# A change to a kernel

A Trainium2 kernel in raw Bass. Each change is traced through the code before it is run; then its result is given, and at the end why.

## The inputs

From the reference program:

~~~python
D_MODEL = 1024
BATCH = 1
SEQ = 256
DEPTH = 2
DEC_BATCH = 1
DEC_SEQ = 64
PAST_LEN = 128
CHUNK = 64
WINDOW = 128
HEAD_DIM = 64
SWA_HEADS = 8
SWA_KV_HEADS = 2
FOX_HEADS = 8
D_FF = 2816
CONV_W = 3
ROPE_THETA = 10000.0
Q_BLOCK = 128
LN_EPS = 1e-5
NEG = -1e30
ALPHA = (2.0 * DEPTH) ** 0.25
BETA = (8.0 * DEPTH) ** -0.25
SWA_Q = SWA_HEADS * HEAD_DIM
SWA_KV = SWA_KV_HEADS * HEAD_DIM
FOX_W = FOX_HEADS * HEAD_DIM
SIZES = [SWA_Q, SWA_KV, SWA_KV, FOX_W, FOX_W, FOX_W, FOX_HEADS, D_MODEL, D_MODEL]
SPLIT_AT = [int(v) for v in np.cumsum(SIZES)[:-1]]
D_IN = int(sum(SIZES))
V_COLS = [(SWA_Q + SWA_KV, SWA_Q + 2 * SWA_KV), (SWA_Q + 2 * SWA_KV + 2 * FOX_W, SWA_Q + 2 * SWA_KV + 3 * FOX_W)]
SCALE = HEAD_DIM ** -0.5
kernel_name = 'hybrid_swa_sink_fox_convffn_stream_step'
_drawn_inputs = setup_inputs
def setup_inputs(seed: int = 0) -> dict:
    key = jax.random.key(seed)
    ks = jax.random.split(key, 32)
    f32 = jnp.float32
    nrm = lambda k, shape, s: jax.random.normal(k, shape, f32) * s
    swa_rows = min(WINDOW, PAST_LEN)
    col_scale = jnp.ones((D_IN,), f32)
    for lo, hi in V_COLS:
        col_scale = col_scale.at[lo:hi].set(BETA)
    return {
        'x_prompt': nrm(ks[0], (BATCH, SEQ, D_MODEL), 1.0),
        'x_sample': nrm(ks[1], (DEC_BATCH, DEC_SEQ, D_MODEL), 1.0),
        'cache_swa_k': nrm(ks[2], (DEPTH, DEC_BATCH, swa_rows, SWA_KV_HEADS, HEAD_DIM), 1.0),
        'cache_swa_v': nrm(ks[3], (DEPTH, DEC_BATCH, swa_rows, SWA_KV_HEADS, HEAD_DIM), 1.0),
        'cache_fox_k': nrm(ks[4], (DEPTH, DEC_BATCH, PAST_LEN, FOX_HEADS, HEAD_DIM), 1.0),
        'cache_fox_v': nrm(ks[5], (DEPTH, DEC_BATCH, PAST_LEN, FOX_HEADS, HEAD_DIM), 1.0),
        'cache_fox_logf': jax.nn.log_sigmoid(1.0 + nrm(ks[6], (DEPTH, DEC_BATCH, PAST_LEN, FOX_HEADS), 1.0)),
        'state_conv': nrm(ks[7], (DEPTH, DEC_BATCH, CONV_W - 1, D_FF), 1.0),
        'w_in': nrm(ks[8], (DEPTH, D_MODEL, D_IN), D_MODEL ** -0.5) * col_scale,
        'b_f': 1.0 + nrm(ks[9], (DEPTH, FOX_HEADS), 0.1),
        'attn_sink': nrm(ks[10], (DEPTH, SWA_HEADS), 0.1),
        'w_pa': nrm(ks[11], (DEPTH, SWA_Q, D_MODEL), SWA_Q ** -0.5),
        'w_pb': nrm(ks[12], (DEPTH, FOX_W, D_MODEL), FOX_W ** -0.5),
        'w_o': nrm(ks[13], (DEPTH, D_MODEL, D_MODEL), D_MODEL ** -0.5) * BETA,
        'ln1_g': 1.0 + nrm(ks[14], (DEPTH, D_MODEL), 0.02),
        'ln1_b': nrm(ks[15], (DEPTH, D_MODEL), 0.02),
        'w_gate': nrm(ks[16], (DEPTH, D_MODEL, D_FF), D_MODEL ** -0.5),
        'w_up': nrm(ks[17], (DEPTH, D_MODEL, D_FF), D_MODEL ** -0.5) * BETA,
        'conv_w': nrm(ks[18], (DEPTH, CONV_W, D_FF), CONV_W ** -0.5),
        'conv_b': nrm(ks[19], (DEPTH, D_FF), 0.01),
        'w_down': nrm(ks[20], (DEPTH, D_FF, D_MODEL), D_FF ** -0.5) * BETA,
        'ln2_g': 1.0 + nrm(ks[21], (DEPTH, D_MODEL), 0.02),
        'ln2_b': nrm(ks[22], (DEPTH, D_MODEL), 0.02),
    }
def setup_inputs(seed=0):
    import zlib
    import numpy as np
    out = dict(_drawn_inputs(seed))
    spreads = {}
    factors = {'cache_fox_k': 4.098,
     'cache_fox_v': 2.743,
     'cache_fox_logf': 8.0,
     'state_conv': 3.173,
     'attn_sink': 64.0,
     'conv_b': 35.562}
    for name, (base, spread) in spreads.items():
        noise = np.random.default_rng([zlib.crc32(name.encode()), seed]).standard_normal(out[name].shape)
        drawn = base * np.exp(spread * noise) if base else spread * noise
        out[name] = __import__('jax').numpy.asarray(drawn.astype(out[name].dtype))
    for name, factor in factors.items():
        out[name] = (out[name] * factor).astype(out[name].dtype)
    return out
~~~

## The kernel

This version passes the check below. Parts that the changes do not touch are left out, as marked.

~~~python
from contextlib import ExitStack
import numpy as np
import concourse.bass as bass
from concourse import mybir
P = 128
F32, F32R, BF16 = mybir.dt.float32, mybir.dt.float32r, mybir.dt.bfloat16
ALU = mybir.AluOpType
ACT = mybir.ActivationFunctionType
AX = mybir.AxisListType
DM, TP, TS, DEPTH, PAST = 1024, 256, 64, 2, 128
HD, DFF, CONV = 64, 2816, 3
CHUNK = 64
# ... lines 13 to 15 left out
PART = (256 + 64) // 4
NEG = -1e30
THETA = 10000.0
TOK = TP + TS
KC = DM // P
FT = DFF // P
KEYS = TOK + PAST
KV = 10
NH = 8
PAIRS = 8
# ... lines 26 to 36 left out
SLOTS = 4
# ... lines 38 to 67 left out
for _u in UNITS:
    if _u is None:
        continue
    if _u[0] == "pab":
        TILES += [("pa", _u[1]), ("pb", _u[1])]
# ... lines 73 to 79 stand in the diff
    kind, i = tile
    return AT[("pab", i)] if kind in ("pa", "pb") else AT[("down", i, 2)] if kind == "down" else AT[tile]
SCHEDULE = {}
def at_unit(u, *step):
    SCHEDULE.setdefault(u, []).append(step)
KEY_TILES = [0, 2, 3, 4, 5]
TOP = -1
at_unit(TOP, "cache", 0)
at_unit(TOP, "cache", 1)
at_unit(TOP, "params", 0)
at_unit(3, "forget", 0)
at_unit(6, "logf", 0)
# ... lines 92 to 103 stand in the diff
    at_unit(_a, "soften", _p)
    at_unit(_a + 2, "turn", _p)
    at_unit(_a + 3, "values", _p)
for _k in range(2):
    at_unit(10 + 3 * _k, "sums", _k)
at_unit(AT[("pab", 2)], "root", 0)
at_unit(AT[("down", 0, 2)], "root", 1)
at_unit(AT[("wo", 1)], "shift", 0)
# ... lines 112 to 120 left out
for _u in range(TOP, NU):
    for _s, _i in SCHEDULE.get(_u, []):
# ... lines 123 to 128 left out
        USES += [(k, _i) for k in {"logf": (), "rope": (), "sums": (), "root": (), "soften": (), "scores": ("s2", "s0", "s1"), "turn": ("t0", "t1", "t2"),
# ... lines 130 to 132 left out
while len(USES) % 4:
    USES.append(None)
USE = {u: n for n, u in enumerate(USES) if u}
# ... lines 136 to 141 stand in the diff
    f = np.zeros((P, CF_ALL), np.float32)
    f[:, CF_ID:CF_ID + P] = np.eye(P)
# ... lines 144 to 146 left out
    pos = np.concatenate([np.arange(TP), PAST + np.arange(TS)]).astype(np.float32)
# ... lines 148 to 154 left out
    back = 2 * CHUNK
# ... lines 156 to 162 left out
def build(nc, A, O):
    (y_prompt, y_sample, p_swa_k, p_swa_v, p_fox_k, p_fox_v, p_logf, p_conv,
     s_swa_k, s_swa_v, s_fox_k, s_fox_v, s_logf, s_conv) = O
    with ExitStack() as ctx:
        def sb(name, shape, dt=F32):
            return ctx.enter_context(nc.sbuf_tensor(name, shape, dt))
        def sem(name):
            return ctx.enter_context(nc.semaphore(name))
# ... lines 171 to 185 left out
        kT = within("kT", 3 * PAIRS * TOK, [P, 5, KEYS])
        kv = within("kv", 3 * PAIRS * TOK + 5 * KEYS, [P, 3, KV * P])
# ... lines 188 to 205 left out
        logf = sb("logf", [NH, TOK])
# ... lines 207 to 211 left out
        logf_t = sb("logf_t", [P, 3, NH])
        stage = sb("stage", [P, 2, TP + P])
# ... lines 214 to 220 left out
        rden = sb("rden", [P, PAIRS, 5])
        EXT = TOK + 4
# ... lines 223 to 228 stand in the diff
        swapped = probs[:, 1, :].rearrange("p (k t) -> p k t", t=TOK)
        vectors = probs[:].rearrange("p a b -> p (a b)").rearrange("p (k t) -> p k t", t=TOK)
# ... lines 231 to 241 left out
        g_halves = conv[:].rearrange("p a b -> p (a b)")[:, 0:DM // 2]
        b_halves = a_ext[:].rearrange("p a b -> p (a b)")[:, 0:DM // 2]
# ... lines 244 to 246 left out
        id32 = cf[:, CF_ID:CF_ID + P]
        mean_w = cf[:, CF_MEAN:CF_MEAN + P]
# ... lines 249 to 254 stand in the diff
        tables_in, forget_in = sem("tables_in"), sem("forget_in")
        matrices_in = sem("matrices_in")
# ... lines 257 to 262 left out
        copied = sem("copied")
        a_gated, b_gated = sem("a_gated"), sem("b_gated")
        spare_done = sem("spare_done")
        cache_turned, logf_turned = sem("cache_turned"), sem("logf_turned")
# ... lines 267 to 270 left out
        z_ready, log_ready, logf_ready, f_ready = sem("z_ready"), sem("log_ready"), sem("logf_ready"), sem("f_ready")
        roped = sem("roped")
        kv_turned, keys_turned = sem("kv_turned"), sem("keys_turned")
# ... lines 274 to 288 left out
        tail_copied, tails_turned = sem("tail_copied"), sem("tails_turned")
# ... lines 290 to 294 left out
        rows_free = sem("rows_free")
        kv_stored, logf_stored, conv_stored, stored = (sem("kv_stored"), sem("logf_stored"), sem("conv_stored"),
# ... lines 297 to 299 left out
        gate_pass = sem("gate_pass")
        def n(l, k, per):
            return l * per + k
        def unit_n(l, u):
# ... lines 304 to 318 stand in the diff
                    "o": (o_split, n(l, i + 1, PAIRS) + 1), "shift": (shift_ready, n(l, i + 1, 2)),
                    "mean": (mean_copied, n(l, i + 1, 2)), "part": (mean_squared, n(l, i + 1, 2)),
                    "square": (var_ready, n(l, i + 1, 2))}[kind]
        def tile_released(l, tile):
            kind, i = tile
# ... lines 324 to 329 stand in the diff
        landed_at = []
        for u in range(NU):
# ... lines 332 to 335 left out
        COLUMNS = slice(P, P + 3)
        Y_PARTS = [(0, 0), (1, 0), (2, 0), (2, 1), (0, 1), (1, 1)]
        Y_BANKS = [bank[6], bank[7], bank[0], bank[1], bank[2], bank[3]]
        Y_SAMPLE, Y_PROMPT = [2, 3], [0, 1, 4, 5]
        def y_half(k):
            half = Y_PARTS[k][1]
            return slice(half * DM // 2, (half + 1) * DM // 2)
        def y_place(k):
            return y_rows[:, Y_PARTS[k][0], y_half(k)]
# ... lines 345 to 352 stand in the diff
            kind, _, c = UNITS[u]
            return (DOWN_CHUNKS[c][1] - DOWN_CHUNKS[c][0] if kind == "down" else KC) * P
        def small_inputs(queue, l):
            def load(dst, src):
                queue.dma_start(dst, src).then_inc(inputs_in[l], 16)
# ... lines 358 to 370 left out
        def _(sp):
            def columns(w, l, c0, width=P):
                return w[l].rearrange("(c p) e -> p c e", p=P)[:, :, c0:c0 + width]
            def x_quarter(q):
                cols = slice(q * DM // 4, (q + 1) * DM // 4)
                sp.dma_start(xin[:, 0:2, cols],
                             A["x_prompt"][0].rearrange("(t p) d -> p t d", p=P)[:, :, cols]).then_inc(x_in[q], 16)
                sp.dma_start(xin[0:TS, 2, cols], A["x_sample"][0][:, cols]).then_inc(x_in[q], 16)
            sp.dma_start(id32, A["const_f"][:, CF_ID:CF_ID + P]).then_inc(matrices_in, 16)
            x_quarter(0)
            x_quarter(1)
            for half in range(2):
                part = slice(half * KC // 2, (half + 1) * KC // 2)
                sp.dma_start(raw[:, 0, :].rearrange("p (c e) -> p c e", e=P)[:, part, :],
                             columns(A["w_in"], 0, C_KA)[:, part, :]).then_inc(first_in[half], 16)
# ... lines 386 to 391 stand in the diff
            for l in range(DEPTH):
                for u in range(NU):
                    if u == AHEAD and l > 0:
                        sp.wait_ge(o_split, n(l, 1, PAIRS))
                        sp.sem_inc(gate_pass, 1)
# ... lines 397 to 402 stand in the diff
                    slot = u % SLOTS
                    sp.wait_ge(lo_made, unit_n(l, u + 1))
                    sp.sem_inc(gate_pass, 1)
                    flat = raw[:, slot, :]
                    dst = flat.rearrange("p (c e) -> p c e", e=P)
                    if kind == "qa":
                        for g in range(2):
                            sp.dma_start(dst[:, :, g * HD:(g + 1) * HD],
                                         columns(A["w_in"], l, C_QA + (i + 4 * g) * HD, HD)).then_inc(landed[slot], 16)
                    elif kind == "pab":
# ... lines 413 to 416 left out
                        sp.dma_start(dst[:, 4:8, :], columns(A["w_pb"], l, i * P)).then_inc(landed[slot], 16)
# ... lines 418 to 421 left out
                    else:
# ... lines 423 to 426 left out
                        sp.dma_start(dst, columns(A[w], l, c0 + i * P)).then_inc(landed[slot], 16)
            for n_done, k in enumerate(Y_PROMPT):
                t = Y_PARTS[k][0]
                sp.wait_ge(y_done, n_done + 1)
                sp.dma_start(y_prompt[0, t * P:(t + 1) * P, y_half(k)], y_place(k)).then_inc(y_stored, 16)
            sp.wait_ge(y_stored, 96)
        @block.gpsimd
        def _(pool):
            def passed(wait_sem, value):
                pool.wait_ge(wait_sem, value)
                pool.sem_inc(gate_pass, 1)
# ... lines 438 to 440 left out
            for l in range(DEPTH):
                pool.dma_start(w_f[:, l, :, :], A["w_in"][l].rearrange("(c p) e -> p c e", p=P)[:, :, C_F:C_F + NH])\
# ... lines 443 to 445 left out
            nc.gpsimd.tensor_copy(cb[:], cb_wide).then_inc(masks_ready, 1)
            for l in range(DEPTH):
# ... lines 448 to 456 stand in the diff
                        pool.dma_start(dst_p[l, 0].rearrange("t h d -> t (h d)"), kv[:, 1, cols]).then_inc(kv_stored, 16)
                        pool.dma_start(dst_s[l, 0, keep:PAST].rearrange("t h d -> t (h d)"),
                                       kv[0:TS, 2, cols]).then_inc(kv_stored, 16)
                    else:
                        pool.dma_start(dst_p[l, 0].rearrange("(t p) h d -> p t (h d)", p=P),
                                       kv[:, 0:2, cols]).then_inc(kv_stored, 16)
                        pool.dma_start(dst_s[l, 0].rearrange("t h d -> t (h d)"),
                                       kv[0:TS, 2, cols]).then_inc(kv_stored, 16)
                def spread_forget(p):
                    out, at = bias[:, p % 2, :], 2 * (p - 4)
                    for hd in range(2):
                        pool.dma_start(out[:, 3 * P * hd:3 * P * (hd + 1)],
                                       f_rows[l, at + hd:at + hd + 1, 0:3 * P].to_broadcast([P, 3 * P])).then_inc(bias_in[p % 2], 16)
                        pool.dma_start(out[hd * TS:(hd + 1) * TS, 6 * P:],
                                       f_rows[l, at + hd:at + hd + 1, 3 * P:].to_broadcast([TS, TS + PAST])).then_inc(bias_in[p % 2], 16)
                def hide(p):
                    out = bias[:, p % 2, :]
                    pool.wait_ge(bias_in[p % 2], 64 * n(l, (p - 4) // 2 + 1, 2))
                    for hd in range(2):
                        part = out[:, 3 * P * hd:3 * P * (hd + 1)]
# ... lines 477 to 482 stand in the diff
                spread_forget(4)
                spread_forget(5)
                hide(4)
                hide(5)
                for p in (6, 7):
# ... lines 488 to 494 stand in the diff
                store_kv(p_swa_k, s_swa_k, 0, 1, True)
                store_kv(p_fox_k, s_fox_k, 2, 4, False)
                passed(tails_turned, n(l, 1, 1))
# ... lines 498 to 500 left out
                passed(logf_stored, 32 * n(l, 1, 1))
                passed(conv_stored, 32 * n(l, 1, 1))
                pool.sem_inc(rows_free, 1)
# ... lines 504 to 512 left out
            pool.wait_ge(kv_stored, 16 * STORES_KV * DEPTH)
            pool.wait_ge(logf_stored, 32 * DEPTH)
            pool.wait_ge(conv_stored, 32 * DEPTH)
            pool.wait_ge(stored, 32 * DEPTH)
        @block.tensor
        def _(pe):
            def claim(l, key):
                at = USE[key]
                back = at - 4
                while back >= 0 and USES[back] is None:
                    back -= 4
                if back >= 0:
                    pe.wait_ge(*released(l, USES[back]))
                elif l > 0:
                    last = len(USES) - 4 + at
                    while USES[last] is None:
                        last -= 4
                    pe.wait_ge(*released(l - 1, USES[last]))
                else:
                    for copied_by in x_copied:
                        pe.wait_ge(copied_by, KC // 2)
                return bank[4 + at % 4]
# ... lines 535 to 539 left out
            def products(out, slot, n_chunks, hi, lo, k0, begin, end, ready=None, c0=0):
                for c in range(n_chunks):
# ... lines 542 to 546 left out
                    mm = pe.matmul(out, wl, hi[:, k0 + c, :], start=False, stop=end and c == n_chunks - 1)
                return mm
            def group(l, u0, count):
# ... lines 550 to 552 left out
                for c in range(KC):
# ... lines 554 to 559 left out
                    for k, out in enumerate(outs):
                        mm = pe.matmul(out, w_hi[:, (u0 + k) % SLOTS, c, :], act_lo[:, c, :], start=False,
                                       stop=c == KC - 1)
                        if c == KC - 1:
                            mm.then_inc(unit_used, 1)
            def unit(l, u):
# ... lines 566 to 574 left out
                if kind == "pab":
                    for part, k0 in (("pa", 0), ("pb", 4)):
                        out = claim_tile(l, (part, i))
                        mm = products(out[:, 0:TOK], slot, 4, o_hi, o_lo, k0, True, True, ready, c0=k0)
                elif kind == "down":
                    k0, k1 = DOWN_CHUNKS[c]
                    out = claim_tile(l, ("down", i)) if c == 0 else bank[TILE[("down", i)] % 4]
                    mm = products(out[:, 0:TOK], slot, k1 - k0, h_hi, h_lo, k0, c == 0, c == 2, ready)
                else:
                    out = claim_tile(l, (kind, i))
                    mm = products(out[:, 0:TOK], slot, KC, act_hi, act_lo, 0, True, True, ready)
                mm.then_inc(unit_used, credit(u))
            def done(mm):
                mm.then_inc(spare_done, 1)
            def turned(out, src):
                rows, cols = src.shape
                if cols == P:
                    return pe.transpose(out, src, id32[0:rows, 0:rows])
                return pe.matmul(out, src, id32[0:rows, 0:rows], start=True, stop=True)
            def settled():
                pe.sem_inc(gate_pass, 1)
            def step(l, kind, i):
# ... lines 597 to 602 left out
                elif kind == "cache" and i == 0:
                    pe.wait_ge(inputs_in[l], 16 * LANDED_INPUTS)
                    b = claim(l, ("cache", 0))
                    for t in range(4):
                        mm = turned(b[:, t * P:(t + 1) * P], kcache[:, (t + 1) * P:(t + 2) * P])
                    done(mm)
                elif kind == "cache":
                    b = claim(l, ("cache", 1))
                    turned(b[:, 0:P], kcache[:, 0:P])
                    done(turned(b[0:NH, P:2 * P], lf_cache[:]))
                elif kind == "forget":
                    pe.wait_ge(forget_in, 16 * DEPTH)
                    b = claim(l, ("forget", 0))
                    settled()
                    for c in range(KC):
                        g = c % 4
# ... lines 619 to 632 stand in the diff
                            spread_rstd(l, 0)
                        step(l, "kv", t)
                elif kind == "kv":
                    b = claim(l, ("kv", i))
                    if i == 0:
                        pe.wait_ge(roped, n(l, 1, 5))
# ... lines 639 to 645 stand in the diff
                elif kind == "scores":
                    scores(l, i)
                elif kind == "turn":
                    pe.wait_ge(probs_ready, n(l, i + 1, PAIRS))
                    pr = probs[:, i % 2, :]
                    for hd in range(2):
                        b = claim(l, (f"t{hd}", i))
                        for k in range(3):
                            c0 = 3 * P * hd + k * P
                            mm = turned(b[:, k * P:(k + 1) * P], pr[:, c0:c0 + P])
# ... lines 656 to 667 left out
                elif kind == "norm":
# ... lines 669 to 674 left out
                    def by_part(out, src, start):
                        for g in range(4):
                            mm = pe.matmul(out[32 * g:32 * (g + 1), 0:PART], mean_w[:, 0:32],
# ... lines 678 to 691 left out
            def last_norm():
                l, i = DEPTH - 1, 1
                def part_sums(out, src, first):
                    for t in range(3):
                        c0 = t * P if t < 2 else TOK - P
                        mm = pe.matmul(out[32 * t:32 * (t + 1), 0:P], mean_w[:, 0:32], src[:, c0:c0 + P], start=first,
# ... lines 698 to 704 left out
                def turn_part(k, chunks=range(KC // 2)):
                    t, half = Y_PARTS[k]
                    c0 = t * P if t < 2 else TP - half * TS
                    for c in chunks:
                        at = (half * KC // 2 + c) * TOK + c0
                        mm = turned(Y_BANKS[k][:, c * P:(c + 1) * P], flat[:, at:at + P])
                    if c == KC // 2 - 1:
                        mm.then_inc(y_turned, 1)
# ... lines 713 to 729 left out
                pe.wait_ge(tails_turned, n(l, 1, 1))
# ... lines 731 to 735 left out
            def spread_rstd(l, i):
                pe.wait_ge(rstd_ready, n(l, i + 1, 2))
                out = rstd_bank(i)
                for g in range(4):
                    mm = pe.matmul(out[:, g * PART:(g + 1) * PART], id32[:, 32 * g:32 * g + 1].to_broadcast([P, P]),
                                   part_rstd, start=True, stop=True)
                mm.then_inc(rstd_spread, 1)
            def scores(l, p):
                fox = p >= 4
                if fox:
                    pe.wait_ge(copied, n(l, COPIED[("qb", p - 4)], N_COPIED))
                else:
                    pe.wait_ge(roped, n(l, p + 2, 5))
# ... lines 749 to 751 left out
                for hd in range(2):
                    mm = pe.matmul(b[hd * HD:(hd + 1) * HD, 0:TS + PAST], q_alone[:, p % 4, hd, :], k[:, TP:KEYS],
# ... lines 754 to 759 left out
                for hd, b in enumerate(outs):
                    rows = slice(hd * HD, (hd + 1) * HD)
                    pe.matmul(b[:, 0:P], qT[rows, p, 0:P], k[rows, 0:P], start=True, stop=False)
                for hd, b in enumerate(outs):
                    rows = slice(hd * HD, (hd + 1) * HD)
                    mm = pe.matmul(b[:, P:3 * P], qT[rows, p, P:TP], k[rows, 0:TP], start=False, stop=True)
                    done(mm)
# ... lines 767 to 773 stand in the diff
                settled()
                f = 6 + p - 4 if fox else 1
                sample = P
                steps = [(lambda v, vc: kv[:, 0, v], lambda hd: probs_t[:, hd, 0:2 * P], 0, TP, True, False),
                         (lambda v, vc: kv[:, 1, v], lambda hd: probs_t[:, hd, 2 * P:3 * P], P, TP, False, True),
                         (lambda v, vc: vcache[:, vc], lambda hd: probs_t[:, 2, hd * TS:(hd + 1) * TS], TP, TOK, False,
# ... lines 780 to 782 left out
                for values_of, probs_of, c0, c1, start, stop in steps:
                    for hd in range(2):
# ... lines 785 to 787 left out
                        mm = pe.matmul(b[rows, c0:c1], values_of(v, vc), probs_of(hd), start=start, stop=stop,
# ... lines 789 to 793 left out
            def turn_x(o):
                pe.wait_ge(x_in[o // 2], 32)
                if o >= len(X_BANKS):
                    back = o - len(X_BANKS)
                    pe.wait_ge(x_copied[back % 2], back // 2 + 1)
                for t in range(3):
                    w = P if t < 2 else TS
                    mm = turned(X_BANKS[o % len(X_BANKS)][:, t * P:t * P + w], xin[0:w, t, o * P:(o + 1) * P])
                done(mm)
            def first_products(k0):
                for k in (k0, k0 + 1):
# ... lines 805 to 809 left out
                    mm = pe.matmul(out, wl, act_hi[:, k, :], start=False, stop=k == KC - 1)
# ... lines 811 to 846 left out
        def _(act):
            sc = nc.scalar
            chain = [0]
            def link(ins):
                chain[0] += 1
                ins.then_inc(act_chain, 1)
# ... lines 853 to 861 left out
            def tile_wait(l, tile):
                act.wait_ge(unit_used, SLOTS + unit_n(l, last_unit(tile) + 1))
                return bank[TILE[tile] % 4]
            def after(l, u):
                kind, i, c = UNITS[u]
                if kind in ("qa", "qb"):
                    b = tile_wait(l, (kind, i))
                    if kind == "qa":
                        swap(l, i + 1, b, SCALE)
                    if kind == "qb":
                        for hd in range(2):
                            rows = slice(hd * HD, (hd + 1) * HD)
                            sc.activation(q_alone[rows, i, hd, :], b[rows, TP:TOK], ACT.Copy, scale=SCALE)
                    sc.activation(qT[:, i + (4 if kind == "qb" else 0), :], b[:, 0:TOK], ACT.Copy,
                                  scale=SCALE).then_inc(copied, 1)
# ... lines 877 to 892 stand in the diff
                                  scale=0.5).then_inc(copied, 1)
                elif kind == "gate":
                    b = tile_wait(l, ("gate", i))
                    e = a_ext[:, i % 2, :]
                    if i >= 2:
                        act.wait_ge(conv_done, n(l, i - 1, FT))
                    sc.copy(e[:, 2:2 + TP], b[:, 0:TP])
                    sc.copy(e[:, 4 + TP:4 + TOK], b[:, TP:TOK]).then_inc(copied, 1)
                    act.wait_ge(copied, n(l, COPIED[("gate", i)], N_COPIED))
# ... lines 902 to 908 left out
                elif kind == "up":
                    act.wait_ge(conv_done, n(l, i + 1, FT))
                    sc.activation(conv[:, i % 2, :], conv[:, i % 2, :], ACT.Gelu_apprx_tanh).then_inc(gelu_done, 1)
# ... lines 912 to 915 left out
            def swap(l, i, b, scale):
                if i >= 3:
                    act.wait_ge(roped, n(l, i - 2, 5))
                for p0 in range(0, P, HD // 2):
                    other = p0 + HD // 2 if p0 % HD == 0 else p0 - HD // 2
                    sc.activation(swapped[p0:p0 + HD // 2, i % 3, :], b[other:other + HD // 2, 0:TOK], ACT.Copy,
                                  scale=scale)
# ... lines 923 to 932 left out
            def h_part(l, j):
# ... lines 934 to 936 left out
                sc.copy(h_hi[:, j, :], hf[:, j % 2, :]).then_inc(h_hi_made, 1)
            def keys_out(l, t):
                b, v = spare(l, ("kv", t))
                act.wait_ge(spare_done, v)
                sc.copy(kv[:, 0:2, t * P:(t + 1) * P], b[:, 0:2 * P].rearrange("p (t c) -> p t c", t=2))
                sc.copy(kv[0:TS, 2, t * P:(t + 1) * P], b[0:TS, 2 * P:3 * P]).then_inc(keys_turned, 1)
            def step(l, kind, i):
                if kind == "forget":
                    b, v = spare(l, ("forget", 0))
                    act.wait_ge(spare_done, v)
                    act.wait_ge(inputs_in[l], 16 * LANDED_INPUTS)
                    sc.activation(fz[:], b[0:NH, 0:TOK], ACT.Identity, bias=b_f[:])
                    sc.copy(fe[:], b[32:32 + NH, 0:TOK]).then_inc(z_begun, 1)
                elif kind == "logf":
                    act.wait_ge(z_ready, n(l, 1, 1))
# ... lines 952 to 954 left out
                elif kind == "scores":
                    pr = probs[:, i % 2, :]
                    for n_done, g in enumerate(IN_ORDER):
# ... lines 958 to 960 left out
                        ins = sc.activation(part, part, ACT.Exp, bias=nmax[:, i, g:g + 1], scale=-1.0,
                                            accum_out=den[:, i, g:g + 1])
                        if g in (1, 3, 4):
                            ins.then_inc(exp_done, 1)
# ... lines 965 to 967 left out
                elif kind == "turn":
                    if i > 0:
                        act.wait_ge(spare_done, spare(l, ("o", i - 1))[1])
# ... lines 971 to 1033 left out
            def first_hi_half(half):
                part = slice(half * KC // 2, (half + 1) * KC // 2)
                act.wait_ge(first_in[half], 16)
                ins = sc.copy(w_hi[:, 0, part, :], raw[:, 0, :].rearrange("p (c e) -> p c e", e=P)[:, part, :])
                if half == 0:
                    ins.then_inc(first_hi, 1)
                else:
                    ins.then_inc(hi_made, credit(0))
# ... lines 1042 to 1079 left out
            for half in range(2):
                act.dma_start(y_sample[0][:, half * DM // 2:(half + 1) * DM // 2],
                              y_samples[half * TS:(half + 1) * TS, :]).then_inc(y_stored, 16)
        @block.vector
        def _(dve):
            ve = nc.vector
            chain = [0]
            def link(ins):
                chain[0] += 1
                ins.then_inc(dve_chain, 1)
# ... lines 1090 to 1097 left out
            def tile_wait(l, tile):
                dve.wait_ge(unit_used, SLOTS + unit_n(l, last_unit(tile) + 1))
                return bank[TILE[tile] % 4]
            def after(l, u):
                kind, i, c = UNITS[u]
                if kind == "pab":
                    b = tile_wait(l, ("pa", i))
                    dve.wait_ge(copied, n(l, COPIED[("gb", i)], N_COPIED))
# ... lines 1106 to 1109 left out
                    b = tile_wait(l, ("pb", i))
                    gb = gates[:, KC + i, :]
                    ve.scalar_tensor_tensor(gb, gb, 1.0, b[:, 0:TOK], ALU.add, ALU.mult).then_inc(b_gated, 1)
                    dve.wait_ge(b_gated, n(l, i + 1, KC))
# ... lines 1114 to 1119 stand in the diff
                    e, cv = a_ext[:, i % 2, :], conv[:, i % 2, :]
                    if i == 0:
                        history(l, 0)
# ... lines 1123 to 1125 left out
                    for s, last in ((0, TP), (1, TOK + 2)):
# ... lines 1127 to 1134 left out
                elif kind == "up":
                    b = tile_wait(l, ("up", i))
# ... lines 1137 to 1149 left out
            def norm_tile(l, kind, norm, o):
# ... lines 1151 to 1159 left out
                b = tile_wait(l, (kind, o))
# ... lines 1161 to 1189 left out
            def step(l, kind, i):
                if kind == "params":
                    b, v = spare(l, ("params", 0))
                    dve.wait_ge(spare_done, v)
# ... lines 1194 to 1200 left out
                elif kind == "cache" and i == 0:
                    b, v = spare(l, ("cache", 0))
                    dve.wait_ge(spare_done, v)
                    ve.tensor_copy(kT[:, 1:5, TOK:KEYS],
                                   b[:, 0:4 * P].rearrange("p (t c) -> p t c", t=4)).then_inc(cache_turned, 1)
                elif kind == "cache":
                    b, v = spare(l, ("cache", 1))
                    dve.wait_ge(spare_done, v)
                    ve.tensor_copy(kT[:, 0, TOK:KEYS], b[:, 0:P])
                    ve.tensor_copy(logf_c[:], b[0:NH, P:2 * P]).then_inc(cache_turned, 1)
                    dve.wait_ge(cache_turned, n(l, 2, 2))
                elif kind == "forget":
                    b, _ = spare(l, ("forget", 0))
                    dve.wait_ge(z_begun, n(l, 1, 1))
                    link(ve.tensor_tensor(fz[:], fz[:], fe[:], ALU.add))
                    link(ve.tensor_tensor(fz[:], fz[:], b[64:64 + NH, 0:TOK], ALU.add))
# ... lines 1217 to 1222 stand in the diff
                    if l > 0:
                        dve.wait_ge(bias_ready, 4 * l)
                    cache0 = P + TOK
                    link(ve.tensor_tensor_scan(fsum[:, P:P + TP], ones8[:], logf[:, 0:TP], 0.0, ALU.mult, ALU.add))
                    link(ve.tensor_tensor_scan(fsum[:, cache0:NF], ones8[:, 0:PAST], logf_c[:], 0.0, ALU.mult,
                                               ALU.add))
                elif kind == "sums" and i == 1:
                    cache0 = P + TOK
# ... lines 1231 to 1242 stand in the diff
                    dve.wait_ge(copied, n(l, COPIED[("ka", 0) if i == 0 else ("qa", i - 1)], N_COPIED))
                    if i > 0:
                        dve.wait_ge(roped, n(l, i, 5))
# ... lines 1246 to 1248 left out
                    if i > 0:
                        for hd in range(2):
                            rows = slice(hd * HD, (hd + 1) * HD)
# ... lines 1252 to 1264 stand in the diff
                        dve.wait_ge(spare_done, spare(l, ("t2", i - 2))[1])
                    if i >= 4:
                        dve.wait_ge(bias_ready, n(l, i - 3, 4))
                    for g in IN_ORDER:
                        key, c0, w = GROUPS[g]
                        b, v = spare(l, (f"s{key}", i))
                        if g in (0, 2, 4):
                            dve.wait_ge(spare_done, v)
# ... lines 1273 to 1282 left out
                elif kind == "soften":
# ... lines 1284 to 1288 left out
                    for g, (key, c0, w) in enumerate(GROUPS):
                        pr = probs[:, i % 2, 3 * P * key + c0:3 * P * key + c0 + w]
                        ins = ve.tensor_scalar(pr, pr, rden[:, i, g:g + 1], None, ALU.mult)
                    ins.then_inc(probs_ready, 1)
                elif kind == "turn":
                    if i > 0:
                        dve.wait_ge(spare_done, spare(l, ("o", i - 1))[1])
                    b, v = spare(l, ("t1", i))
                    dve.wait_ge(spare_done, v)
# ... lines 1298 to 1398 left out
            def first_lo_half(half):
# ... lines 1400 to 1404 left out
                ins = ve.tensor_tensor(w_lo[:, 0, part, :], raw[:, 0, :].rearrange("p (c e) -> p c e", e=P)[:, part, :],
# ... lines 1406 to 1473 left out
~~~

## The check

Each version is built for the chip and then run in the instruction-level simulator with its race detector on. The run must end, and the outputs must be finite and agree with the reference within bounds. A version can fail by a data race, a semaphore race, a deadlock, NaN or inf, wrong values, a read of memory that it has not written, or a refusal by the build. The simulator fills memory that was never written with NaN and refuses most reads of bytes that still belong to an earlier tile.

## Change 1, to the kernel above

~~~diff
--- before.py
+++ after.py
@@ -73,7 +73,7 @@
     elif _u[0] != "down" or _u[2] == 0:
         TILES.append(_u[:2])
 TILE = {t: n for n, t in enumerate(TILES)}
-BY_SCALAR = ("ka", "va", "qa", "kb", "vb", "qb", "ga", "gb", "gate")
+BY_SCALAR = ("ka", "qa", "kb", "qb", "ga", "gb", "gate")
 COPIED = {t: n + 1 for n, t in enumerate([t for t in TILES if t[0] in BY_SCALAR])}
 N_COPIED = len(COPIED)
 def last_unit(tile):
@@ -92,12 +92,8 @@
 at_unit(2, "rope", 0)
 at_unit(3, "rope", 1)
 at_unit(4, "rope", 2)
-at_unit(9, "logft", 0)
-at_unit(4, "kv", 1)
 at_unit(5, "rope", 3)
 at_unit(6, "rope", 4)
-for _t in range(4):
-    at_unit(14 + _t, "kv", 6 + _t)
 for _p in range(PAIRS):
     _a = 8 + 3 * _p
     at_unit(_a, "scores", _p)
@@ -136,6 +132,9 @@
 USED = {u: n + 1 for n, u in enumerate(u for u in USE if u[0] not in ("part", "square"))}
 N_USES = len(USED)
 KV_TILES = [("ka", 0), ("va", 0)] + [("kb", t) for t in range(4)] + [("vb", t) for t in range(4)]
+V_TILES = [1, 6, 7, 8, 9]
+V_AWAY = {6: 0, 18: 1, 19: 2, 20: 3, 21: 4}
+V_BACK = {8: 0, 19: 1, 20: 2, 21: 3, 22: 4}
 LANDED_INPUTS = 12
 STORES_KV = 8
 def constants():
@@ -223,6 +222,7 @@
         a_ext = sb("a_ext", [P, 2, EXT])
         conv = sb("conv", [P, 2, EXT - 2])
         hf = stage[:, :, 0:TOK]
+        v_blocks = [stage[:, 1, 0:TOK], conv[:, 0, 0:TOK], conv[:, 1, 0:TOK], a_ext[:, 0, 4:EXT], a_ext[:, 1, 4:EXT]]
         tails = sb("tails", [P, 4 * FT])
         tails_t = sb("tails_t", [4 * FT, P])
         merged_a = probs_t[:].rearrange("p a b -> p (a b)")[:, 0:2 * TOK].rearrange("p (a b) -> p a b", a=2)
@@ -249,6 +249,10 @@
         cos, sin = cf[:, CF_COS:CF_COS + TOK], cf[:, CF_SIN:CF_SIN + TOK]
         cb_wide = kv[:].rearrange("p a b -> p (a b)")[:, 0:CB_ALL]
         f_rows = nc.dram_tensor("f_rows", (DEPTH, NH, NF), F32, kind="Internal").ap()
+        v_rows = nc.dram_tensor("v_rows", (DEPTH, len(V_TILES), TOK, P), F32, kind="Internal").ap()
+        v_turned, v_zeroed = sem("v_turned"), sem("v_zeroed")
+        v_away = [sem(f"v_away{k}") for k in range(len(V_TILES))]
+        v_back = [sem(f"v_back{k}") for k in range(len(V_TILES))]
         f_stored = sem("f_stored")
         bias_in, bias_ready = [sem("bias_in0"), sem("bias_in1")], sem("bias_ready")
         masks_in, masks_ready = sem("masks_in"), sem("masks_ready")
@@ -304,15 +308,11 @@
             return l * NU + u
         def rstd_bank(i):
             return bank[(TILE[("gate", 1)] + 1) % 4 if i == 0 else 3]
-        def values_count(i):
-            return 1 if i == 1 else i - 4
         def released(l, key):
             kind, i = key
             return {"params": (params_ready, n(l, 1, 1)), "cache": (cache_turned, n(l, i + 1, 2)),
                     "forget": (z_ready, n(l, 1, 1)),
-                    "logft": (logf_turned, n(l, 1, 1)),
-                    "kv": (keys_turned, n(l, KEY_TILES.index(i) + 1, 5)) if i in KEY_TILES
-                    else (kv_turned, n(l, values_count(i), 5)), "tails": (tails_turned, n(l, 1, 1)),
+                    "kv": (keys_turned, n(l, (KEY_TILES + [i]).index(i) + 1, 5)), "tails": (tails_turned, n(l, 1, 1)),
                     "s2": (masked, n(l, 5 * i + 1, 5 * PAIRS)), "s0": (masked, n(l, 5 * i + 3, 5 * PAIRS)),
                     "s1": (masked, n(l, 5 * i + 5, 5 * PAIRS)), "t0": (turned_act, n(l, 2 * i + 1, 2 * PAIRS)),
                     "t1": (turned_dve, n(l, i + 1, PAIRS)), "t2": (turned_act, n(l, 2 * i + 2, 2 * PAIRS)),
@@ -324,6 +324,7 @@
             if kind in BY_SCALAR:
                 return copied, n(l, COPIED[tile], N_COPIED)
             return {"pa": (a_gated, n(l, i + 1, KC)), "pb": (b_gated, n(l, i + 1, KC)),
+                    "va": (v_turned, n(l, 1, 5)), "vb": (v_turned, n(l, i + 2, 5)),
                     "wo": (r_ready, n(l, i + 1, 2 * KC)), "down": (r_ready, n(l, KC + i + 1, 2 * KC)),
                     "up": (h_ready, n(l, i + 1, FT))}[kind]
         per_slot = [0] * SLOTS
@@ -345,8 +346,6 @@
         y_samples = y_rows[:, 2, 0:DM // 2]
         X_BANKS = bank[3:8]
         block = ctx.enter_context(nc.Block())
-        def value_stage(i):
-            return 1 if i == 1 else i % 2
         def spare(l, key):
             return bank[4 + USE[key] % 4], FIRST + n(l, USED[key], N_USES)
         def width(u):
@@ -386,6 +385,22 @@
             sp.sem_inc(landed[0], 16)
             x_quarter(2)
             x_quarter(3)
+            def blocks_away(l, k):
+                sp.wait_ge(v_turned, n(l, k + 1, len(V_TILES)))
+                sp.sem_inc(gate_pass, 1)
+                for a in range(4):
+                    sp.dma_start(v_rows[l, k, :, 32 * a:32 * (a + 1)].rearrange("(b i) j -> i b j", i=32),
+                                 v_blocks[k][32 * a:32 * (a + 1), :].rearrange("i (b j) -> i b j", j=32))\
+                        .then_inc(v_away[k], 16)
+            def values_back(l, k):
+                cols = slice(V_TILES[k] * P, (V_TILES[k] + 1) * P)
+                sp.wait_ge(v_away[k], 64 * n(l, 1, 1))
+                sp.sem_inc(gate_pass, 1)
+                if k == 0:
+                    sp.wait_ge(masks_ready, 1)
+                    sp.sem_inc(gate_pass, 1)
+                sp.dma_start(kv[:, 0:2, cols], v_rows[l, k, 0:TP].rearrange("(t p) d -> p t d", p=P)).then_inc(v_back[k], 16)
+                sp.dma_start(kv[0:TS, 2, cols], v_rows[l, k, TP:TOK]).then_inc(v_back[k], 16)
             def cached_values(l):
                 for cols, name in ((slice(0, P), "cache_swa_v"), (slice(P, 5 * P), "cache_fox_v")):
                     sp.dma_start(vcache[:, cols], A[name][l, 0].rearrange("t h d -> t (h d)")).then_inc(vcache_in, 16)
@@ -397,6 +412,10 @@
                         small_inputs(sp, l)
                     if u == AHEAD + 2:
                         cached_values(l)
+                    if u in V_AWAY:
+                        blocks_away(l, V_AWAY[u])
+                    if u in V_BACK:
+                        values_back(l, V_BACK[u])
                     if UNITS[u] is None or (l, u) == (0, 0):
                         continue
                     kind, i, c = UNITS[u]
@@ -448,9 +467,6 @@
                 keep = PAST - TS
                 pool.dma_start(s_swa_k[l, 0, 0:keep], A["cache_swa_k"][l, 0, TS:PAST]).then_inc(stored, 16)
                 pool.dma_start(s_swa_v[l, 0, 0:keep], A["cache_swa_v"][l, 0, TS:PAST]).then_inc(stored, 16)
-                passed(logf_turned, n(l, 1, 1))
-                pool.dma_start(p_logf[l, 0].rearrange("(t p) h -> p t h", p=P), logf_t[:, 0:2, :]).then_inc(logf_stored, 16)
-                pool.dma_start(s_logf[l, 0], logf_t[0:TS, 2, :]).then_inc(logf_stored, 16)
                 def store_kv(dst_p, dst_s, f0, nf, window_only):
                     cols = slice(f0 * P, (f0 + nf) * P)
                     if window_only:
@@ -477,6 +493,12 @@
                         nc.gpsimd.tensor_tensor(part, cb[:, CB_FOX:CB_FOX + 3 * P], part, ALU.subtract)
                     part = out[:, 6 * P:]
                     nc.gpsimd.tensor_tensor(part, cb[:, CB_SMP:CB_ALL], part, ALU.subtract).then_inc(bias_ready, 1)
+                passed(z_ready, n(l, 1, 1))
+                if l == 0:
+                    pool.wait_ge(masks_ready, 1)
+                for f in V_TILES:
+                    ins = nc.gpsimd.memset(kv[TS:P, 2, f * P:(f + 1) * P], 0.0)
+                ins.then_inc(v_zeroed, 1)
                 passed(f_ready, n(l, 1, 1))
                 pool.dma_start(f_rows[l], fsum[:]).then_inc(f_stored, 16)
                 passed(f_stored, 16 * n(l, 1, 1))
@@ -488,7 +510,13 @@
                     passed(masked, n(l, 5 * (p - 2) + 5, 5 * PAIRS))
                     spread_forget(p)
                     hide(p)
-                passed(kv_turned, n(l, 5, 5))
+                passed(logf_ready, n(l, 1, 1))
+                pool.dma_start(p_logf[l, 0].rearrange("t h -> h t"), logf[:, 0:TP],
+                               allow_slow_non_contiguous=True).then_inc(logf_stored, 16)
+                pool.dma_start(s_logf[l, 0].rearrange("t h -> h t"), logf[:, TP:TOK],
+                               allow_slow_non_contiguous=True).then_inc(logf_stored, 16)
+                for k in range(len(V_TILES)):
+                    passed(v_back[k], 32 * n(l, 1, 1))
                 store_kv(p_swa_v, s_swa_v, 1, 1, True)
                 store_kv(p_fox_v, s_fox_v, 6, 4, False)
                 passed(keys_turned, n(l, 5, 5))
@@ -619,14 +647,6 @@
                         mm = pe.matmul(b[32 * g:32 * g + NH, 0:TOK], w_f[:, l, c, :], xT[:, c, :], start=c < 4,
                                        stop=c >= 4)
                     done(mm)
-                elif kind == "logft":
-                    pe.wait_ge(logf_ready, n(l, 1, 1))
-                    b = claim(l, ("logft", 0))
-                    settled()
-                    for t in range(3):
-                        w = P if t < 2 else TS
-                        mm = turned(b[0:w, t * NH:(t + 1) * NH], logf[:, t * P:t * P + w])
-                    done(mm)
                 elif kind == "keys":
                     for k, t in enumerate(KEY_TILES):
                         if k == 2:
@@ -639,7 +659,7 @@
                         src = kT[:, 0, :]
                     else:
                         pe.wait_ge(copied, n(l, COPIED[KV_TILES[i]], N_COPIED))
-                        src = kT[:, i - 1, :] if 2 <= i < 6 else stage[:, value_stage(i), :]
+                        src = kT[:, i - 1, :]
                     for t in range(3):
                         mm = turned(b[:, t * P:(t + 1) * P], src[:, t * P:(t + 1) * P])
                     done(mm)
@@ -767,7 +787,8 @@
             def values(l, p):
                 fox = p >= 4
                 pe.wait_ge(vcache_in, 32 * n(l, 1, 1))
-                pe.wait_ge(kv_turned, n(l, values_count(6 + p - 4) if fox else 1, 5))
+                pe.wait_ge(v_zeroed, n(l, 1, 1))
+                pe.wait_ge(v_back[p - 3 if fox else 0], 32 * n(l, 1, 1))
                 pe.wait_ge(turned_act, n(l, 2 * p + 2, 2 * PAIRS))
                 pe.wait_ge(turned_dve, n(l, p + 1, PAIRS))
                 b = claim(l, ("o", p))
@@ -877,16 +898,10 @@
                 elif kind == "kb":
                     b = tile_wait(l, (kind, i))
                     sc.copy(kT[:, 1 + i, 0:TOK], b[:, 0:TOK]).then_inc(copied, 1)
-                elif kind in ("ka", "va", "vb"):
+                elif kind == "ka":
                     b = tile_wait(l, (kind, i))
-                    k = 0 if kind == "ka" else value_stage(1 if kind == "va" else 6 + i)
-                    if kind == "vb":
-                        back = ("kv", 6 + i - 2) if i >= 2 else ("kv", 1)
-                        act.wait_ge(spare_done, spare(l, back)[1])
-                        act.wait_ge(roped, n(l, 1, 5))
-                    if kind == "ka":
-                        swap(l, 0, b, 1.0)
-                    sc.copy(stage[:, k, 0:TOK], b[:, 0:TOK]).then_inc(copied, 1)
+                    swap(l, 0, b, 1.0)
+                    sc.copy(stage[:, 0, 0:TOK], b[:, 0:TOK]).then_inc(copied, 1)
                 elif kind in ("ga", "gb"):
                     b = tile_wait(l, (kind, i))
                     sc.activation(gates[:, i + (KC if kind == "gb" else 0), :], b[:, 0:TOK], ACT.Tanh,
@@ -1114,6 +1129,10 @@
                     ve.tensor_tensor(ma, ma, gb, ALU.add).then_inc(m_ready, 1)
                     if i > 0:
                         merged_lo(l, i - 1)
+                elif kind in ("va", "vb"):
+                    k = 0 if kind == "va" else i + 1
+                    b = tile_wait(l, (kind, i))
+                    ve.transpose(v_blocks[k], b[:, 0:TOK]).then_inc(v_turned, 1)
                 elif kind == "wo" or (kind == "down" and c == 2):
                     norm_tile(l, kind, 0 if kind == "wo" else 1, i)
                 elif kind == "gate":
@@ -1217,6 +1236,7 @@
                     ve.tensor_tensor(fz[:], fz[:], b[96:96 + NH, 0:TOK], ALU.add).then_inc(z_ready, 1)
                 elif kind == "logf":
                     dve.wait_ge(log_ready, n(l, 1, 1))
+                    dve.wait_ge(rows_free, n(l, 1, 1))
                     ve.scalar_tensor_tensor(logf[:], fz[:], 0.0, fe[:], ALU.min, ALU.subtract).then_inc(logf_ready, 1)
                 elif kind == "sums" and i == 0:
                     dve.wait_ge(logf_ready, n(l, 1, 1))
@@ -1231,12 +1251,6 @@
                     link(ve.tensor_tensor_scan(fsum[:, P + TP:cache0], ones8[:, 0:TS], logf[:, TP:TOK],
                                                fsum[:, NF - 1:NF], ALU.mult, ALU.add))
                     ve.tensor_copy(fsum[:, 0:P], fsum[:, P:2 * P]).then_inc(f_ready, 1)
-                elif kind == "logft":
-                    b, v = spare(l, ("logft", 0))
-                    dve.wait_ge(spare_done, v)
-                    dve.wait_ge(rows_free, n(l, 1, 1))
-                    ve.tensor_copy(logf_t[:, 0:2, :], b[:, 0:2 * NH].rearrange("p (t h) -> p t h", t=2))
-                    ve.tensor_copy(logf_t[0:TS, 2, :], b[0:TS, 2 * NH:3 * NH]).then_inc(logf_turned, 1)
                 elif kind == "rope":
                     x = stage[:, 0, 0:TOK] if i == 0 else qT[:, i - 1, :]
                     out = kT[:, 0, 0:TOK] if i == 0 else qT[:, i - 1, :]
@@ -1252,13 +1266,6 @@
                             ve.tensor_tensor(q_alone[rows, i - 1, hd, :], roped_a[rows, TP:TOK], roped_b[rows, TP:TOK],
                                              ALU.add)
                     ve.tensor_tensor(out, roped_a[:], roped_b[:], ALU.add).then_inc(roped, 1)
-                elif kind == "kv":
-                    b, v = spare(l, ("kv", i))
-                    dve.wait_ge(spare_done, v)
-                    if i == 1:
-                        dve.wait_ge(masks_ready, 1)
-                    ve.tensor_copy(kv[:, 0:3, i * P:(i + 1) * P],
-                                   b[:, 0:3 * P].rearrange("p (t c) -> p t c", t=3)).then_inc(kv_turned, 1)
                 elif kind == "scores":
                     dve.wait_ge(masks_ready, 1)
                     if i >= 2:
~~~

### Trace

1. The hunks, in order.
 - `BY_SCALAR` loses "va" and "vb", so `COPIED` and `N_COPIED` shrink.
 - The schedule loses "logft" and the value "kv" steps, so `USES` shifts over banks 4 to 7.
 - `V_TILES`, `V_AWAY` and `V_BACK` appear.
 - `v_blocks` aliases `stage[:,1]`, `conv` and `a_ext`; DRAM `v_rows` and semaphores `v_turned`, `v_zeroed`, `v_away[5]`, `v_back[5]` are added.
 - `released` and `tile_released` are rewritten; `value_stage` goes.
 - SP gains `blocks_away` and `values_back`.
 - Pool gains memsets of `kv[64:128,2]`, log-f stores from `logf`, and new waits.
 - PE loses "logft"; `values` waits on `v_zeroed` and `v_back`.
 - ACT keeps "ka" only. DVE gains a transpose and a `rows_free` wait in "logf", and loses "logft" and "kv".

2. Is the permutation right? `ve.transpose(v_blocks[k], b[:, 0:TOK])` reads fp32 PSUM [128, 320]. The Trainium skill says VectorE transposes independent 32x32 blocks. So block (a, b) gives out[32a+i, 32b+j] = in[32a+j, 32b+i], which is feature 32a+j of token 32b+i. The DMA source is `[32, 10, 32]` indexed i, b, j. The destination `"(b i) j -> i b j"` has token 32b+i and column 32a+j. First block a=0, b=0: token i, feature j. Last, a=3, b=9: token 288+i, feature 96+j. Tokens end at 319 and features at 127. The layout agrees.

3. Shapes. `a_ext[:,0,4:EXT]` is 324-4 = 320 columns; `conv[:,0,0:320]` fits in 322; `stage[:,1,0:320]` fits in 384. Return: `v_rows[l,k,0:256]` as `(t p) d -> p t d` is [128,2,128], matching `kv[:,0:2,cols]`. Rows 256:320 are [64,128], matching `kv[0:TS,2,cols]`. Each SBUF side keeps partitions in dim 0, and no DMA touches PSUM. VectorE may read PSUM.

4. Counts. `v_turned` rises by one per value tile, va then vb0 to vb3. `tile_released` gives n(l,1,5) for va and n(l,i+2,5) for vb, so vb3 is 5, then 10 in layer 1. `blocks_away(l,k)` waits 5l+k+1: consistent. `v_away[k]` gets 4x16 = 64 per layer, against 64(l+1). `v_back[k]` gets 32, against 32(l+1). Each wait is the complete sum of all DMAs issued so far on that semaphore, and the next layer's batch comes after a dependent chain; partial arrivals cannot satisfy it.

5. Who writes all of `kv[:,2]` now? Formerly the copy filled 128 rows. `memset(kv[TS:P, 2, ...])` fills rows 64:128 of blocks 1, 6, 7, 8, 9, and the DMA fills 0:64. The increment sits on the fifth memset alone. Each Q7 core handles its own 16 partitions in order, so the last instruction's completion on all cores covers the earlier four. `values` waits `v_zeroed` at l+1 before reading. No unwritten row of these blocks remains.

6. Does the memset or return DMA hit the masks or the previous layer? In layer 0, `cb_wide` aliases `kv`; Pool waits `masks_ready`, and SP does so for k=0 before every return DMA. In layer 1, Pool waits `z_ready` 2, produced after PE's forget products, which follow layer 0's down products in PE order. The return waits on `v_away`, hence on layer-1 products. The layer-0 store reads of `kv` precede the layer-1 memset in Pool's program, but issue is not completion; the `kv_stored` wait that guards reuse lies in omitted lines. The printed change removes no `kv_stored` wait.

7. May gate copies or convolution overwrite `v_blocks` while the away DMA still reads? ACT's gate 0 writes `e[:, 2:258]` and 260:324 with no `v_away` wait. However, PE's `values` for p=4..7 waits `v_back[1..4]`, and those transfers were issued after the full `v_away` waits. Gate products come after wo, which needs every o. ACT waits on `unit_used` from PE. The same chain covers `conv` and `hf`. History columns 258:260 of `a_ext` are overwritten by v blocks; `history(l, 0)` is called at gate 0, after that use, while columns 0:2 stay untouched because the view begins at 4. The call for tile 1 is not printed.

8. Reverse direction in layer 1: va rewrites `stage[:,1]`, last `hf` of j=21. ACT's `h_hi` copy of it feeds layer-0 down products, and va's products follow those. Conv and `a_ext` readers likewise finish before. Closed by `tile_wait` on `unit_used`.

9. Does SP stall its own weight stream? It waits for va at u=6 with units 0 to 5 already issued; the old schedule transposed va at unit 4, so va is no later. For vb0, u=18 against the old transposition at 14; vb3, u=21 against 17. Returns: u=8 serves values 0 at 8+3 = 11; u=19 serves p=4 at 23; u=22 serves p=7 at 32. Every return is issued before the weights of the unit that needs it, so no circle appears.

10. Does Pool close a circle? It waits `z_ready`, memsets, then carries the bias flow for pairs 4 to 7 as before. Only afterwards does it wait on `v_back`. Layer 1's memset waits for the end of layer-0 Pool work, none of which needs layer 1. `masked` for pairs 4 and 5 needs values of earlier pairs, whose `v_zeroed` is already signalled.

11. Is `rows_free` satisfiable at logf? It was awaited with the same n(l,1,1) in "logft", before Pool's first printed `rows_free` increment could be reached, since Pool waited `logf_turned` earlier. An initial increment must therefore exist in omitted lines. In layer 1 the value 2 comes after layer-0 `logf_stored` reaches 32, so rewriting `logf` follows its DMA reads. The wait moved from unit 9 to 6, and the printed end-of-layer waits refer to layer 0.

12. Log-f stores: `p_logf[l,0].rearrange("t h -> h t")` is [8,256], matching `logf[:,0:TP]`; sample is [8,64]. Two increments of 16 keep `logf_stored` at 32. The slow four-byte destination is declared by `allow_slow_non_contiguous=True`. 2048 elements is heavy but small in total.

13. Removed waits: ACT's vb waits guarded `stage` slots, now used by ka alone. DVE's masks wait for kv is replaced on SP. `released("kv")` keeps key indices 1 to 5. With value uses gone, `claim` recomputes four-back holders from `USES`, and `released` covers each printed kind. Any pinning of uses in the omitted lines cannot be judged.

14. Weighing: no printed line yields a certain fault. The riskiest new access is the away DMA from `conv` and `a_ext`, closed by `pe.wait_ge(v_back[...])` ahead of wo and gate. Remaining risk lies in omitted users of the shifted spare banks and in the builder's acceptance of the fp32 PSUM transpose. A pass is forecast.

Verdict before the run: it passes the check (chance of passing: 77 in 100).

### Result

The version passed the check. It also gave the right result on a Trainium2 chip.

## Why change 1 passed

A near version failed with a data race:

~~~text
RaceCondition: Single-core race (core 0)
WRITE(kv_55) without proper synchronization with prior op READ(kv_55) which is Pool instruction #21, but this WRITE is only synchronized with Pool instructions through #4. The current op is SDMA packets on HWDGE queue of SP (qSPDynamicHW) engines 0,1,2,3,4,5,6,7,8,9,10,11,12,13,14,15 (#28 on engine 0).
Prior Instruction I-964 :  PL TensorCopy wait:S[masks_in]>=16 out=[dt.bfloat16@cb_set:[[960, 128], [1, 960]]] in=[dt.float32@kv_55_set:[[3840, 128], [1, 960]]]  update:S[masks_ready]++1
[cut]
~~~

From that version to this one:

~~~diff
--- before.py
+++ after.py
@@ -397,4 +397,7 @@
                 sp.wait_ge(v_away[k], 64 * n(l, 1, 1))
                 sp.sem_inc(gate_pass, 1)
+                if k == 0:
+                    sp.wait_ge(masks_ready, 1)
+                    sp.sem_inc(gate_pass, 1)
                 sp.dma_start(kv[:, 0:2, cols], v_rows[l, k, 0:TP].rearrange("(t p) d -> p t d", p=P)).then_inc(v_back[k], 16)
                 sp.dma_start(kv[0:TS, 2, cols], v_rows[l, k, TP:TOK]).then_inc(v_back[k], 16)
~~~

The place that could most easily have broken is the return of the values into `kv`. `cb_wide` is a view of `kv`, and Pool's `tensor_copy(cb[:], cb_wide)` reads it; the message gives that read as 960 of 3840 columns, so flat columns 0 to 959. The first return has `V_TILES[0]` = 1 and writes `kv[:, 0:2, 128:256]`, of which `kv[:, 0, 128:256]` (128 to 255) lies inside that range; k=1 (768 to 895) and part of k=2 (896 to 959) overlap as well.

The removed DVE "kv" step held `dve.wait_ge(masks_ready, 1)` for this write. The new writer is an SP DMA, which inherits nothing from it. The deciding rule comes from the message: the write must be synchronized with the read named as Pool instruction #21, and without the wait it was synchronized only through #4. The printed copy increments `masks_ready`, and `sp.wait_ge(masks_ready, 1)` under `if k == 0` is the line that restores the order. The later returns stand behind it in SP's program, and the semaphore stays at least 1 in layer 1.

The two versions differ in that wait and its `gate_pass` increment. The message does not print the write's range, so the k=0 DMA into `kv[:, 0:2, cols]` is the likely one. The near version on a chip: not run.

The trace in hindsight. The forecast was right. Step 6 decided it: "SP does so for k=0 before every return DMA". It also asks about the memset; with the message's 960 columns, the memset (flat 2688 onward) does not touch the masks.

Step 13, "now used by ka alone", is false: `v_blocks[0]` is `stage[:, 1, 0:TOK]`, and `hf` views both slots. Step 12's "2048 elements" counts the prompt only; both stores make 8 x 320 = 2560 per layer. Step 14 ranks the away DMA as riskiest; the near run failed at the return.

Steps 6, 7, 9, 11 and 13 lean on left-out lines: `kv_stored` reuse, unit order, the first `rows_free`, spare-bank users. The passes on simulator and chip settle that the fp32 PSUM transpose builds and gives right values.

To carry over. When a buffer's writer moves from one engine to a DMA queue, list every wait in the removed writer, including those that guard an aliased view such as `cb_wide`, and check that the new queue waits for the same readers.
